# A change to a kernel

A Trainium2 kernel in raw Bass. Each change is traced through the code before it is run; then its result is given, and at the end why.

## The inputs

From the reference program:

~~~python
D_MODEL = 1024
BATCH = 1
SEQ = 256
DEPTH = 2
CHUNK = 64
HEAD_DIM = 64
BLOCK_Q = 128
EPS = 1e-6
A_HEADS = 8
A_KV_HEADS = 2
WINDOW = 128
WINDOW_CHUNKS = WINDOW // CHUNK
B_HEADS = 8
C_HEADS = 8
N_BRANCHES = 3
A_Q = A_HEADS * HEAD_DIM
A_KV = A_KV_HEADS * HEAD_DIM
B_W = B_HEADS * HEAD_DIM
C_W = C_HEADS * HEAD_DIM
IN_SIZES = (A_Q, A_KV, A_KV, B_W, B_W, B_W, B_HEADS, C_W, C_W, C_W, N_BRANCHES * D_MODEL)
IN_COLS = sum(IN_SIZES)
FORGET_OFF = A_Q + 2 * A_KV + 3 * B_W
PEER_HEADS = 8
PEER_NKEYS = 128
PEER_EXPERTS = PEER_NKEYS * PEER_NKEYS
PEER_DKEY = 128
PEER_TOPK = 16
PEER_BLOCK = 128
ADA_PARTS = 6
kernel_name = "chunk_causal_hybrid_gated_mixers_peer"
_drawn_inputs = setup_inputs
def setup_inputs(seed: int = 0) -> dict:
    key = jax.random.key(seed)
    ks = jax.random.split(key, 24)
    f32 = jnp.float32
    D, L = D_MODEL, DEPTH
    def nrm(k, shape, scale):
        return jax.random.normal(k, shape, f32) * scale
    col_scale = jnp.ones((IN_COLS,), f32).at[FORGET_OFF:FORGET_OFF + B_HEADS].set(0.1)
    return {
        'x': nrm(ks[0], (BATCH, SEQ, D), 1.0),
        'c': nrm(ks[1], (BATCH, D), 1.0),
        'w_ada': nrm(ks[2], (L, D, ADA_PARTS * D), 0.5 * D ** -0.5),
        'b_ada': nrm(ks[3], (L, ADA_PARTS * D), 0.02),
        'norm1_g': 1.0 + nrm(ks[4], (L, D), 0.02),
        'w_in': nrm(ks[5], (L, D, IN_COLS), D ** -0.5) * col_scale,
        'b_gate': nrm(ks[6], (L, N_BRANCHES, D), 0.02),
        'q_norm_a': 1.0 + nrm(ks[7], (L, HEAD_DIM), 0.02),
        'k_norm_a': 1.0 + nrm(ks[8], (L, HEAD_DIM), 0.02),
        'sinks': nrm(ks[9], (L, A_HEADS), 0.5),
        'q_norm_b': 1.0 + nrm(ks[10], (L, HEAD_DIM), 0.02),
        'k_norm_b': 1.0 + nrm(ks[11], (L, HEAD_DIM), 0.02),
        'b_forget': 2.0 + 4.0 * jax.random.uniform(ks[12], (L, B_HEADS), f32),
        'w_out_a': nrm(ks[13], (L, A_Q, D), A_Q ** -0.5),
        'w_out_b': nrm(ks[14], (L, B_W, D), B_W ** -0.5),
        'w_out_c': nrm(ks[15], (L, C_W, D), C_W ** -0.5),
        'w_out': nrm(ks[16], (L, D, D), D ** -0.5),
        'norm2_g': 1.0 + nrm(ks[17], (L, D), 0.02),
        'w_query': nrm(ks[18], (L, D, PEER_HEADS * PEER_DKEY), D ** -0.5),
        'q_norm_peer': 1.0 + nrm(ks[19], (L, PEER_DKEY), 0.02),
        'sub_keys_1': nrm(ks[20], (L, PEER_HEADS, PEER_NKEYS, PEER_DKEY // 2), (PEER_DKEY // 2) ** -0.5),
        'sub_keys_2': nrm(ks[21], (L, PEER_HEADS, PEER_NKEYS, PEER_DKEY // 2), (PEER_DKEY // 2) ** -0.5),
        'expert_u': nrm(ks[22], (L, PEER_EXPERTS, D), D ** -0.5),
        'expert_v': nrm(ks[23], (L, PEER_EXPERTS, D), 0.5),
    }
def setup_inputs(seed=0):
    import zlib
    import numpy as np
    out = dict(_drawn_inputs(seed))
    spreads = {}
    factors = {'norm1_g': 5.408,
     'b_gate': 8.0,
     'q_norm_a': 8.0,
     'k_norm_a': 8.0,
     'sinks': 7.264,
     'q_norm_b': 8.0,
     'k_norm_b': 8.0,
     'norm2_g': 3.197,
     'q_norm_peer': 3.22}
    for name, (base, spread) in spreads.items():
        noise = np.random.default_rng([zlib.crc32(name.encode()), seed]).standard_normal(out[name].shape)
        drawn = base * np.exp(spread * noise) if base else spread * noise
        out[name] = jnp.asarray(drawn.astype(out[name].dtype))
    for name, factor in factors.items():
        out[name] = (out[name] * factor).astype(out[name].dtype)
    return out
~~~

## The kernel

This version passes the check below. Parts that the changes do not touch are left out, as marked.

~~~python
import concourse.bass as bass
from concourse import mybir
from contextlib import ExitStack
DEPTH, SEQ, D = 2, 256, 1024
P = 128
KC = D // P
HD = 64
HEADS = 8
EPS = 1e-6
PEER_HEADS, TOPK, NKEYS = 8, 16, 128
NEG = -1e30
N_QKV = 32
N_GATE = 3 * KC
N_BR = 12
# ... lines 15 to 41 stand in the diff
RAW = 4
SPLIT = 4
AHEAD = 3
O_GATE = N_QKV
O_BR = O_GATE + N_GATE
O_OUT = O_BR + N_BR
O_QUERY = O_OUT + N_OUT
O_PEER = O_QUERY + N_QUERY
OUTS = O_PEER + NKEYS
# ... lines 51 to 55 left out
C_ID, C_ONE, C_IOTA, C_ZERO, C_EPS, C_C = 0, 128, 256, 384, 385, 386
NCONST = 386 + KC
X_BLK, X_TRI, X_CM, X_BT = 0, 128, 256, 640
NMIX = 1024
def trunk(nc, stream, par_dram, const_dram, mix_dram, taba_dram, keys_dram, front_dram, ada_dram, x_dram, out_dram):
# ... lines 61 to 63 left out
    with ctx:
        def sb(name, shape, dt=f32):
            return ctx.enter_context(nc.sbuf_tensor(name, shape, dt))
        def sem(name):
            return ctx.enter_context(nc.semaphore(name))
# ... lines 69 to 72 left out
        mov_hi = sb("mov_hi", [P, 12, SEQ], f32r)
        mov_lo = sb("mov_lo", [P, 12, SEQ], f32r)
        w_hi = mov_hi[:, KC:KC + 4, :]
        w_lo = mov_lo[:, KC:KC + 4, :]
        const = sb("const", [P, NCONST])
        par_all = sb("par_all", [P, DEPTH, NPAR])
        par = sb("par", [P, NPAR])
        silu_c = sb("silu_c", [P, D])
        mod = sb("mod", [P, N_ADA])
        amp = sb("amp", [P, 2, KC])
        gain = sb("gain", [P, 2])
        small = sb("small", [P, 96])
        idx1T = sb("idx1T", [P, SEQ])
# ... lines 86 to 98 stand in the diff
        c_tmp, c_silu, c_col = small[:, 80:88], small[:, 88:96], const[:, C_C:C_C + KC]
        arena = sb("arena", [P, NKEYS, SEQ])
        flat = arena[:, :, :].rearrange("p a b -> p (a b)")
        used = [0]
        def part(n):
            a = flat[:, used[0]:used[0] + n]
            used[0] += n
# ... lines 106 to 115 left out
        mix = part(NMIX)
        blk, tri = mix[:, X_BLK:X_BLK + P], mix[:, X_TRI:X_TRI + P]
        cmask, btab = mix[:, X_CM:X_CM + 384], mix[:, X_BT:X_BT + 384]
        assert used[0] <= NKEYS * SEQ, used
        ada_front = flat[:, 0:ADA_FIRST * 1024].rearrange("p (t c) -> p t c", t=ADA_FIRST)
        ada_slot = [onehot_a.rearrange("p a b -> p (a b)"),
                    projT[:, VB:VB + 4, :].rearrange("p k s -> p (k s)"),
# ... lines 123 to 129 stand in the diff
        queryT = part(KC * SEQ).rearrange("p (k s) -> p k s", s=SEQ)
        score_at = used[0]
        score = part(16 * 256).rearrange("p (u c) -> p u c", u=16)
        rest = part(2 * 128).rearrange("p (r c) -> p r c", r=2)
        cand = part(256)
# ... lines 135 to 140 left out
        assert used[0] <= NKEYS * SEQ, used
        used[0] = score_at
        sq2 = part(KC * SEQ).rearrange("p (k s) -> p k s", s=SEQ)
        used[0] = keys_at
# ... lines 145 to 148 left out
        assert used[0] <= query_at
        used[0] = query_at
        pick = part(8 * 256)
        ftok = arena[:, 0:8, :].rearrange("p a b -> p (a b)").rearrange("p (b c) -> p b c", b=2)
        fl = sq[0:HEADS, 0:4, :]
        pj = [ctx.enter_context(nc.psum_tensor(f"pj{i}", [P, 512], f32)) for i in range(2)]
        wk = ctx.enter_context(nc.psum_tensor("wk", [P, 6, 512], f32))
        wkf = wk[:, :, :].rearrange("p b c -> p (b c)")
# ... lines 157 to 162 stand in the diff
        c_exp = sem("c_exp")
        c_ready = sem("c_ready")
        c_spread = sem("c_spread")
        c_row = sem("c_row")
        front_loaded = [sem(f"front_loaded{i}") for i in range(4)]
        ada_loaded = [sem(f"ada_loaded{i}") for i in range(ADA_SLOTS)]
        late_loaded = [sem(f"late_loaded{i}") for i in range(LATE_SLOTS)]
        ada_used = sem("ada_used")
        late_used = sem("late_used")
        raw_loaded = [sem(f"raw_loaded{i}") for i in range(RAW)]
        hi_done = sem("hi_done")
        lo_done = sem("lo_done")
        tile_done = sem("tile_done")
        out_free = sem("out_free")
# ... lines 177 to 222 left out
        s_ready = sem("s_ready")
        s_copied = sem("s_copied")
        g_arg = sem("g_arg")
        g_exp = sem("g_exp")
        route_ready = sem("route_ready")
# ... lines 228 to 239 stand in the diff
        f_tok2 = sem("f_tok2")
        f_tr = sem("f_tr")
        stored = sem("stored")
        waits_met = sem("waits_met")
        act_step = sem("act_step")
        dve_step = sem("dve_step")
        def wait_alone(eng, s, value):
            eng.wait_ge(s, value)
            eng.sem_inc(waits_met, 1)
        block = ctx.enter_context(nc.Block())
        @block.sync
        def _(sp):
            sp.dma_start(const[:, :], const_dram).then_inc(c_loaded, 16)
            sp.dma_start(x[:, :, :], x_dram).then_inc(setup_loaded, 16)
            sp.dma_start(par_all[:, :, :], par_dram).then_inc(setup_loaded, 16)
            for j in range(AHEAD):
                sp.dma_start(raw[j][:, :], stream[j]).then_inc(raw_loaded[j], 16)
            for j in range(4):
                f = slice(j * ADA_FIRST // 4, (j + 1) * ADA_FIRST // 4)
                sp.dma_start(ada_front[:, f, :], front_dram[:, f, :]).then_inc(front_loaded[j], 16)
            for j in range(AHEAD, RAW):
                sp.dma_start(raw[j][:, :], stream[j]).then_inc(raw_loaded[j], 16)
            with sp.Fori(0, DEPTH) as l:
                L0 = l * TILES
                def refill(t, j):
                    sp.wait_ge(lo_done, t + 1)
                    sp.dma_start(raw[j % RAW][:, :], stream[t + RAW]).then_inc(raw_loaded[j % RAW], 16)
                def refills(first, last):
                    with sp.Fori(0, (last - first) // RAW) as i:
                        for j in range(RAW):
                            refill(L0 + i * RAW + (first + j), first + j)
# ... lines 271 to 273 left out
                wait_alone(sp, arena_free, l + 1)
                refills(0, N_QKV)
                sp.dma_start(mix, mix_dram).then_inc(tables, 16)
                sp.dma_start(taba, taba_dram).then_inc(tables, 16)
                modulation(0)
                for j in range(N_GATE):
                    if j == AHEAD:
                        sp.wait_ge(vtr, 2 * l + 2)
                        modulation(1)
                        modulation(2)
                    refill(L0 + (T_GATE + j), j)
                    if j >= AHEAD:
                        sp.wait_ge(ada_used, l * ADA_QKV + (j - AHEAD + 1))
                        modulation(j - AHEAD + ADA_SLOTS)
                refills(T_BR, T_OUT)
                for j in range(AHEAD):
                    refill(L0 + (T_OUT + j), j)
                sp.wait_ge(keys_free, l + 1)
# ... lines 292 to 298 stand in the diff
                    for j in range(12):
                        k = (2, 3, 0, 1)[j // 3]
                        if j % 3 == 0 and not (last and k < 2):
# ... lines 302 to 316 stand in the diff
                sp.wait_ge(raw_loaded[j], (DEPTH * TILES // RAW + 1) * 16)
            sp.wait_ge(stored, 16)
        @block.gpsimd
        def _(pool):
# ... lines 321 to 326 stand in the diff
                act.wait_ge(raw_loaded[j % RAW], 16 + load_count(t, j))
                act.wait_ge(tile_done, t + 1)
                nc.scalar.activation(hi[j % SPLIT][:, :], raw[j % RAW][:, :], ACT.Copy).then_inc(hi_done, 1)
            def load_count(t, j):
                return (t - (j % RAW)) * (16 // RAW)
            nc.scalar.preload_act_table_set("natural_log_exp_and_others")
            act.wait_ge(c_loaded, 16)
            nc.scalar.activation(c_tmp, c_col, ACT.Exp, scale=-1.0).then_inc(c_exp, 1)
            act.wait_ge(c_spread, 1)
            nc.scalar.activation(silu_c[:, :], wkf[:, 2048:3072], ACT.Copy).then_inc(c_row, 1)
            for j in range(AHEAD):
                head(j, j)
            act.wait_ge(setup_loaded, 32)
            with act.Fori(0, DEPTH) as l:
# ... lines 341 to 347 left out
                def norm(n, sq):
                    act.wait_ge(ss_ready, 2 * l + n + 1)
                    link(nc.scalar.activation(rstd, wk[:, 0, 0:SEQ], ACT.Ln, bias=eps, scale=1.0 / D))
                    nc.scalar.activation(rstd, rstd, ACT.Exp, scale=-0.5).then_inc(rstd_ready, 1)
                    for k in range(KC):
                        shift = (MS1, MS2)[n] + k
                        act.wait_ge(h_ready, l * H_READY + ((0, H_2)[n] + k + 1))
                        nc.scalar.activation(mov_hi[:, k, :], sq[:, k, :], ACT.Identity,
                                             bias=mod[:, shift:shift + 1]).then_inc(h_hi, 1)
# ... lines 357 to 361 left out
                with act.Fori(0, N_QKV // 4) as i:
                    for j in range(4):
                        t = L0 + i * 4 + j
                        head(t + AHEAD, j + AHEAD)
                        act.wait_ge(tile_done, t + 1 + SPLIT)
                        nc.scalar.activation(projT[:, bass.ds(i * 4 + j, 1), :].squeeze(1), pj[j % 2][:, 0:SEQ],
                                             ACT.Copy).then_inc(out_free, 1)
                def gate(n):
                    t = L0 + (T_GATE + n)
                    head(t + AHEAD, n + AHEAD)
                    act.wait_ge(tile_done, t + 1 + SPLIT)
                    nc.scalar.activation(projT[:, N_QKV + n, :], pj[n % 2][:, 0:SEQ], ACT.Identity,
                                         bias=par[:, PBG + n:PBG + n + 1]).then_inc(out_free, 1)
# ... lines 375 to 378 left out
                act.wait_ge(out_free, l * OUTS + (O_GATE + 2))
# ... lines 380 to 393 left out
                for br, (first, between) in enumerate(((4, {1: [5], 5: [6], 7: [7]}),
# ... lines 395 to 397 left out
                    for h in range(HEADS):
                        for b, (c0, c1) in enumerate(((0, 128), (128, 384))):
                            e = nc.scalar.activation(prob[:, h, c0:c1], prob[:, h, c0:c1], ACT.Exp,
                                                     bias=negm[:, b * 8 + h:b * 8 + h + 1],
# ... lines 402 to 433 left out
                act.wait_ge(out_free, l * OUTS + (O_BR + 2))
# ... lines 435 to 439 left out
                for k in range(KC):
                    act.wait_ge(br_add, l * N_BR + (2 * N_BR // 3 + k // 2 + 1))
                    nc.scalar.activation(mov_hi[:, k, :], merged[:, k, :], ACT.Copy).then_inc(h_hi, 1)
                nc.scalar.preload_act_table_set("natural_log_exp_and_others")
                with act.Fori(0, N_OUT // 4) as i:
                    for j in range(4):
                        head(L0 + i * 4 + (T_OUT + AHEAD + j), j + AHEAD)
                        act.wait_ge(out_free, l * OUTS + i * 4 + (O_OUT + 3 + j))
# ... lines 448 to 451 left out
                with act.Fori(0, N_QUERY // 4) as i:
                    for j in range(4):
                        t = L0 + i * 4 + (T_QUERY + j)
                        head(t + AHEAD, j + AHEAD)
                        act.wait_ge(tile_done, t + 1 + SPLIT)
                        nc.scalar.activation(queryT[:, bass.ds(i * 4 + j, 1), :].squeeze(1), pj[j % 2][:, 0:SEQ],
                                             ACT.Copy).then_inc(out_free, 1)
                act.wait_ge(out_free, l * OUTS + (O_PEER + 2))
# ... lines 460 to 464 left out
                nc.scalar.activation(sqf, sqf, ACT.Exp, scale=-0.5).then_inc(q_rr, 1)
# ... lines 466 to 472 left out
                def early_group(i, j, ahead=True):
                    t = L0 + i * 4 + (T_PEER + j)
                    if ahead:
                        head(t + AHEAD, j + AHEAD)
                    act.wait_ge(tile_done, t + 1 + SPLIT)
                    nc.scalar.activation(arena[:, bass.ds(i * 4 + j, 1), :].squeeze(1), pj[j % 2][:, 0:SEQ],
                                         ACT.Gelu_apprx_tanh).then_inc(out_free, 1)
                for j in range(4):
                    early_group(l * 0, j, j >= 2)
                with act.Fori(1, EXP_AT // 4) as i:
                    for j in range(4):
                        early_group(i, j)
                nc.scalar.preload_act_table_set("natural_log_exp_and_others")
                act.wait_ge(g_arg, l + 1)
                nc.scalar.activation(top_s, top_s, ACT.Exp).then_inc(g_exp, 1)
                nc.scalar.preload_act_table(ACT.Gelu_apprx_tanh)
                with act.Fori(EXP_AT // 4, EARLY // 4) as i:
# ... lines 490 to 543 stand in the diff
                w_heads(NKEYS - 1, 3)
                for j in range(1, 4):
                    head(t + j + AHEAD, j + AHEAD)
                act.wait_ge(tile_done, L0 + TILES + SPLIT)
                for e in range(2):
                    nc.scalar.activation(ftok[:, 1, e * 512:(e + 1) * 512], wk[:, 4 + e, :], ACT.Copy)\
                        .then_inc(f_tok2, 1)
        @block.vector
        def _(dve):
# ... lines 553 to 557 left out
            def rest_of(t, j):
                dve.wait_ge(hi_done, t + 1)
                nc.vector.tensor_tensor(lo[j % SPLIT][:, :], raw[j % RAW][:, :], hi[j % SPLIT][:, :].bitcast(f32),
                                        ALU.subtract).then_inc(lo_done, 1)
            def modulate(tile, col, used):
                nc.vector.scalar_tensor_tensor(tile, tile, 1.0, silu_c[:, :], ALU.mult, ALU.mult, accum_out=col)\
                    .then_inc(used, 1)
# ... lines 565 to 568 left out
            nc.vector.tensor_tensor(c_silu, c_col, c_tmp, ALU.mult).then_inc(c_ready, 1)
            dve.sem_inc(arena_free, 1)
# ... lines 571 to 573 left out
            dve.sem_inc(x_ready, KC)
# ... lines 575 to 579 left out
            with dve.Fori(0, DEPTH) as l:
# ... lines 581 to 587 left out
                def norm(n, sq):
                    def scaled(k):
                        nc.vector.scalar_tensor_tensor(sq[:, k, :], x[:, k, :], amp[:, n, k:k + 1], rstd, ALU.mult,
                                                       ALU.mult).then_inc(h_ready, 1)
# ... lines 592 to 854 left out
                assert early[0] <= EXP_AT
                split_early(EXP_AT - early[0])
# ... lines 857 to 859 left out
                nc.vector.tensor_tensor(top_s, top_s, gr.unsqueeze(2).to_broadcast([P, 16, 16]),
                                        ALU.mult).then_inc(route_ready, 1)
                split_early(ROUTE_AT - early[0])
                for n, dst in enumerate((idx1T, idx2T, gateT)):
                    for b in range(2):
                        dve.wait_ge(route_tr, 6 * l + 2 * n + b + 1)
# ... lines 866 to 927 stand in the diff
                rest_of(t + AHEAD, AHEAD)
                w_rests(NKEYS - 1, 3, NKEYS)
                for j in range(1, 4):
                    rest_of(t + j + AHEAD, j + AHEAD)
                dve.wait_ge(late_used, (l + 1) * ADA_LATE + ADA_FIRST)
                link(nc.vector.tensor_tensor(mod[:, MG2:MS1], mod[:, MG2:MS1], par[:, MG2:MS1], ALU.add))
                dve.wait_ge(tile_done, L0 + TILES + SPLIT)
                for e in range(2):
                    nc.vector.tensor_copy(ftok[:, 0, e * 512:(e + 1) * 512], wk[:, 2 + e, :]).then_inc(f_tok, 1)
                for k in range(KC):
                    if k % 2 == 0:
                        dve.wait_ge(f_tr, 4 * l + k // 2 + 1)
                    nc.vector.scalar_tensor_tensor(
                        x[:, k, :], wk[:, F_BANK[k // 2], (k % 2) * SEQ:(k % 2 + 1) * SEQ],
                        mod[:, MG2 + k:MG2 + k + 1], x[:, k, :], ALU.mult, ALU.add).then_inc(x_ready, 1)
                dve.wait_ge(x_ready, l * KC + 2 * KC)
                dve.sem_inc(arena_free, 1)
        @block.tensor
        def _(pe):
            def product(out, w_h, w_l, m_h, m_l, first, last):
                pe.matmul(out, w_h, m_h, start=first, stop=False)
                pe.matmul(out, w_h, m_l, start=False, stop=False)
                return pe.matmul(out, w_l, m_h, start=False, stop=last)
            def chunk(j, k):
# ... lines 952 to 959 stand in the diff
                last = pe.matmul(wkf[:, 2048 + k * P:2048 + (k + 1) * P], c_silu[:, k:k + 1].to_broadcast([P, P]), ident,
                                 start=True, stop=True)
            last.then_inc(c_spread, 1)
            with pe.Fori(0, DEPTH) as l:
                L0 = l * TILES
                def squares(n, sq, k):
                    pe.wait_ge(sq_ready, 2 * KC * l + (n * KC + k + 1))
                    last = pe.matmul(wk[:, 0, 0:SEQ], ones, sq[:, k, :], start=k == 0, stop=k == KC - 1)
                    if k == KC - 1:
                        last.then_inc(ss_ready, 1)
                def project(t, j, o, bank, chunks=None):
                    pe.wait_ge(lo_done, t + 1)
                    pe.wait_ge(out_free, l * OUTS + o + 1)
                    for k in range(KC):
                        if chunks is not None:
                            pe.wait_ge(mov_ready, l * M_READY + (chunks + k + 1))
                        last = product(pj[bank][:, 0:SEQ], *chunk(j, k), mov_hi[:, k, :], mov_lo[:, k, :],
                                       k == 0, k == KC - 1)
                    return last
# ... lines 979 to 981 left out
                with pe.Fori(0, N_QKV // 8) as i:
                    for j in range(8):
                        project(L0 + i * 8 + j, j, i * 8 + j, j % 2, None if j else 0).then_inc(tile_done, 1)
                def gate(n):
                    project(L0 + (T_GATE + n), n, O_GATE + n, n % 2).then_inc(tile_done, 1)
                pe.wait_ge(out_free, l * OUTS + (O_GATE + 2))
                for b in range(2):
                    for n, t in enumerate(V_TILES):
                        c = b * 1536 + n * P
                        last = pe.transpose(wkf[:, c:c + P], projT[:, t, b * P:(b + 1) * P], ident)
                    last.then_inc(vtr, 1)
                pe.wait_ge(tables, 32 * l + 32)
                for g, (t0, n) in enumerate(((QA, 5), (QB, 8))):
# ... lines 995 to 1000 left out
                    for k in range(n):
                        last = pe.matmul(wkf[:, k * SEQ:(k + 1) * SEQ], blk, (sq, merged)[g][:, k, :], start=True, stop=True)
                    last.then_inc(qk_ss, 1)
# ... lines 1004 to 1006 left out
                for br in range(2):
# ... lines 1008 to 1010 left out
                    def scores(h):
# ... lines 1012 to 1022 left out
                        for q0, nk, c0 in ((0, P, 0), (P, 2 * P, P)):
                            last = pe.matmul(s[:, c0:c0 + nk], q[:, q0:q0 + P], k[:, 0:nk], start=True, stop=br == 0)
                            if br:
                                last = pe.matmul(s[:, c0:c0 + nk], hot, fl[:, 3, 0:nk], start=False, stop=True)
                        last.then_inc(score_ready, 1)
                    def turn(h):
# ... lines 1029 to 1032 left out
                        for c in range(3):
                            last = pe.transpose(wk[:, h % 2, c * P:(c + 1) * P], prob[:, h, c * P:(c + 1) * P], ident)
# ... lines 1035 to 1107 left out
                for n in range(6):
                    br, b = n // 2, n % 2
                    for c in range(4):
                        last = pe.transpose(wk[:, n, c * P:(c + 1) * P], ytok[:, b, br, c * P:(c + 1) * P], ident)
                    last.then_inc(ytr, 1)
                for n in range(N_BR):
                    br, j = n // 4, n % 4
                    pe.wait_ge(mov_ready, l * M_READY + (M_MIX + 2 * br + 2))
                    pe.wait_ge(lo_done, L0 + (T_BR + n + 1))
                    pe.wait_ge(out_free, l * OUTS + (O_BR + n + 1))
                    for o in range(2):
                        for k in range(4):
                            last = product(pj[j % 2][:, o * SEQ:(o + 1) * SEQ], *chunk(j, 4 * o + k),
                                           mov_hi[:, br * 4 + k, :], mov_lo[:, br * 4 + k, :], k == 0, k == 3)
                    last.then_inc(tile_done, 1)
                for k in range(N_OUT):
                    project(L0 + (T_OUT + k), k, O_OUT + k, k % 2, None if k else M_MERGED).then_inc(tile_done, 1)
# ... lines 1125 to 1128 left out
                with pe.Fori(0, N_QUERY // 4) as i:
                    for j in range(4):
                        project(L0 + i * 4 + (T_QUERY + j), j, i * 4 + (O_QUERY + j), j % 2,
                                None if j else M_2).then_inc(tile_done, 1)
                pe.wait_ge(rstd_ready, 2 * l + 2)
                def early_tile(j):
                    project(L0 + (T_PEER + j), j, O_PEER + j, j % 2).then_inc(tile_done, 1)
                early_tile(0)
                pe.wait_ge(q_sq, l + 1)
                for k in range(KC):
                    last = pe.matmul(wkf[:, k * SEQ:(k + 1) * SEQ], ones, sq2[:, k, :], start=True, stop=True)
                last.then_inc(q_ss, 1)
# ... lines 1141 to 1143 left out
                for u in range(16):
# ... lines 1145 to 1147 left out
                    pe.matmul(wk[:, (u // 2) % 6, (u % 2) * 256:(u % 2 + 1) * 256], queryT[:, h, b * P:(b + 1) * P],
# ... lines 1149 to 1151 left out
                with pe.Fori(1, ROUTE_AT // 4) as i:
                    for j in range(4):
                        project(L0 + i * 4 + (T_PEER + j), j, i * 4 + (O_PEER + j), j % 2).then_inc(tile_done, 1)
                pe.wait_ge(route_ready, l + 1)
                pe.wait_ge(s_copied, 8 * l + 8)
                tsf = top_s.rearrange("p u k -> p (u k)")
                for n, src in enumerate((idx_tok[:, 0, :], idx_tok[:, 1, :], tsf)):
                    for b in range(2):
                        pe.transpose(wk[:, 2 * n + b, 0:P], src[:, b * P:(b + 1) * P], ident).then_inc(route_tr, 1)
# ... lines 1161 to 1178 stand in the diff
                    for b in range(2):
# ... lines 1180 to 1201 stand in the diff
                        pe.wait_ge(f_tok2, 2 * l + (k // 4 + 1))
                    for b in range(2):
                        c = (k % 2) * SEQ + b * P
                        last = pe.transpose(wk[:, F_BANK[k // 2], c:c + P], ftok[:, b, k * P:(k + 1) * P], ident)
                    if k % 2:
                        last.then_inc(f_tr, 1)
# ... lines 1208 to 1210 left out
def _lay_out(np, i):
    qh = [h for t in range(4) for h in (t, t + 4)]
    tiles = []
    for l in range(DEPTH):
        w = i["w_in"][l]
        cut = np.split(w, [512, 640, 768, 1280, 1792, 2304, 2312, 2824, 3336, 3848], axis=1)
        qa, ka, va, qb, kb, vb, fb, qc, kc, vc, gates = cut
        qa = qa.reshape(D, 8, HD)[:, qh].reshape(D, 512)
        fb = np.concatenate([fb, np.zeros((D, P - 8), fb.dtype)], 1)
        blank = np.zeros((D, P), w.dtype)
        tiles.append(_rows(np.concatenate([qa, ka, va, qb, kb, vb, fb, qc, kc, vc, blank], 1)))
        tiles.append(_rows(gates))
        for b in "abc":
            wo = i["w_out_" + b][l]
            t = wo.reshape(4, P, 4, 2, P).transpose(2, 1, 3, 0, 4)
            tiles.append(t.reshape(4, P, 1024))
        tiles.append(_rows(i["w_out"][l]))
# ... lines 1228 to 1237 stand in the diff
    ada = np.concatenate([ada[ADA_FIRST:], np.zeros((ADA_FIRST, P, 1024), ada.dtype)])
    par = np.zeros((P, DEPTH, NPAR), np.float32)
    for l in range(DEPTH):
        q = par[:, l]
        q[:, PB_ADA:PB_ADA + 48] = np.roll(i["b_ada"][l].reshape(48, P).T, -ADA_FIRST, axis=1)
# ... lines 1243 to 1245 left out
        for c, n in ((PQA, "q_norm_a"), (PKA, "k_norm_a"), (PQB, "q_norm_b"), (PKB, "k_norm_b")):
            q[:, c] = np.concatenate([i[n][l], i[n][l]])
# ... lines 1248 to 1250 left out
    r = np.arange(P)
    const = np.zeros((P, NCONST), np.float32)
    const[:, C_ID:C_ID + P] = np.eye(P)
    const[:, C_ONE:C_ONE + P] = 1
    mix = np.zeros((P, NMIX), np.float32)
# ... lines 1256 to 1258 left out
    before = (r[:, None] < r[None]).astype(np.float32)
# ... lines 1260 to 1263 left out
    chunk = r // 64
# ... lines 1265 to 1291 left out
~~~

## The check

Each version is built for the chip and then run in the instruction-level simulator with its race detector on. The run must end, and the outputs must be finite and agree with the reference within bounds. A version can fail by a data race, a semaphore race, a deadlock, NaN or inf, wrong values, a read of memory that it has not written, or a refusal by the build. The simulator fills memory that was never written with NaN and refuses most reads of bytes that still belong to an earlier tile.

## Change 1, to the kernel above

~~~diff
--- before.py
+++ after.py
@@ -15,27 +15,30 @@
 N_OUT = KC
 N_QUERY = KC
 N_PEER = 2 * NKEYS
-EARLY = 88
-EXP_AT = EARLY - 8
-ROUTE_AT = EARLY - 4
-BOTH = NKEYS - EARLY
+EARLY = 96
+SCRATCH_AT = 88
+EXP_AT = 80
+ROUTE_AT = 84
+STEPS = NKEYS - EARLY
+QUADS = SEQ // 4
+STEP_TOK = SEQ // STEPS
 T_GATE = N_QKV
 T_BR = T_GATE + N_GATE
 T_OUT = T_BR + N_BR
 T_QUERY = T_OUT + N_OUT
 T_PEER = T_QUERY + N_QUERY
-T_BOTH = T_PEER + EARLY
-T_DOWN = T_BOTH + 2 * BOTH
+T_MIX = T_PEER + EARLY
+T_DOWN = T_PEER + NKEYS
 TILES = T_PEER + N_PEER
-assert TILES == T_DOWN + EARLY
+assert TILES == T_DOWN + NKEYS and STEP_TOK == 8
 N_ADA = 6 * KC
 ADA_FIRST = 2 * KC
 ADA_QKV = 3 * KC
 ADA_LATE = 3 * KC
 ADA_SLOTS = 3
 LATE_SLOTS = 4
+LATE_AT = 32
 MG1, MS2, MC2, MG2, MS1, MC1 = (KC * n for n in range(6))
-HOT_B = 3 * SEQ // 16
 H_2, H_READY = KC, 2 * KC
 HI_MERGED, HI_2, HI_READY = KC, 2 * KC, 3 * KC
 M_MIX, M_MERGED, M_2, M_READY = KC, KC + 6, 2 * KC + 6, 3 * KC + 6
@@ -86,13 +89,11 @@
         idx2T = sb("idx2T", [P, SEQ])
         gateT = sb("gateT", [P, SEQ])
         onehot_a = sb("onehot_a", [P, 8, NKEYS])
-        onehot_b = w_hi.rearrange("p a b -> p (a b)").rearrange("p (r i) -> p r i", r=8)
-        act_g = onehot_a[:, 0:4, :].rearrange("p a b -> p (a b)").rearrange("p (r s) -> p r s", r=2)
-        rstd = act_g[:, 0, :]
+        onehot_b = [w.rearrange("p a b -> p (a b)").rearrange("p (r i) -> p r i", r=8) for w in (w_hi, w_lo)]
+        rstd = onehot_a[:, 0:2, :].rearrange("p a b -> p (a b)")
         ident = const[:, C_ID:C_ID + P]
         ones = const[:, C_ONE:C_ONE + P]
         iota = const[:, C_IOTA:C_IOTA + P]
-        zero = const[:, C_ZERO:C_ZERO + 1].to_broadcast([P, P])
         eps = const[:, C_EPS:C_EPS + 1]
         mx, negm, den, sinkd = small[:, 0:16], small[:, 16:32], small[:, 32:48], small[:, 48:64]
         rden = small[:, 64:80]
@@ -123,7 +124,7 @@
                     projT[:, VC:VC + 4, :].rearrange("p k s -> p (k s)")]
         late_slot = [arena[:, 8 + 4 * n:12 + 4 * n, :].rearrange("p a b -> p (a b)") for n in range(LATE_SLOTS)]
         stick = prob.rearrange("p h c -> p (h c)")[:, 0:8 * 384].rearrange("p (r n c) -> p r n c", r=2, n=4)
-        used[0] = EARLY * SEQ
+        used[0] = SCRATCH_AT * SEQ
         keys_at = used[0]
         skeys = part(PEER_HEADS * 256).rearrange("p (h c) -> p h c", h=PEER_HEADS)
         query_at = used[0]
@@ -157,6 +158,10 @@
         F_BANK = (2, 4, 3, 5)
         def group_of(n):
             return arena[:, n, :] if isinstance(n, int) else arena[:, bass.ds(n, 1), :].squeeze(1)
+        def step_tokens(n):
+            return arena[:, :, n * STEP_TOK:(n + 1) * STEP_TOK].rearrange("p i (q t) -> p i q t", q=2)
+        def step_weights(n):
+            return wk[:, 2 + n % 2 * 2:4 + n % 2 * 2, :].rearrange("p q (i t) -> p i q t", t=4)
         c_loaded = sem("c_loaded")
         setup_loaded = sem("setup_loaded")
         setup_step = sem("setup_step")
@@ -228,12 +233,12 @@
         route_tr = sem("route_tr")
         route_in = sem("route_in")
         hot_a = sem("hot_a")
-        hot_b = sem("hot_b")
+        hot_b = [sem("hot_b_even"), sem("hot_b_odd")]
         hot_used = sem("hot_used")
         hot_dist = sem("hot_dist")
         g_times = sem("g_times")
         g_free = sem("g_free")
-        w_made = sem("w_made")
+        act_stored = sem("act_stored")
         w_head = sem("w_head")
         w_rest = sem("w_rest")
         f_tok = sem("f_tok")
@@ -292,7 +297,7 @@
                 sp.dma_start(skeys, keys_dram[l]).then_inc(keys_in, 16)
                 for j in range(AHEAD, RAW):
                     refill(L0 + (T_OUT + j), j)
-                refills(T_OUT + RAW, T_DOWN)
+                refills(T_OUT + RAW, T_DOWN + LATE_AT)
                 def late(n, slot):
                     sp.dma_start(late_slot[slot], ada_dram[l * N_ADA + n]).then_inc(late_loaded[slot], 16)
                 def late_block(i, first, last):
@@ -302,15 +307,15 @@
                             if not (first and k >= 2):
                                 sp.wait_ge(late_used, l * ADA_LATE + i * 4 + (ADA_FIRST + (-1, 0, 1, 2)[j // 3]))
                             late(i * 4 + (ADA_QKV + 2 + j // 3), k)
-                        refill(L0 + i * 12 + (T_DOWN + j), j)
-                wait_alone(sp, w_made, (l + 1) * BOTH)
+                        refill(L0 + i * 12 + (T_DOWN + LATE_AT + j), j)
+                wait_alone(sp, w_rest, l * NKEYS + (8 + 4 * LATE_SLOTS))
                 late(ADA_QKV, 0)
                 late(ADA_QKV + 1, 1)
                 late_block(l * 0, True, False)
                 with sp.Fori(1, ADA_LATE // 4 - 1) as i:
                     late_block(i, False, False)
                 late_block(l * 0 + (ADA_LATE // 4 - 1), False, True)
-                refills(T_DOWN + 3 * ADA_LATE, TILES)
+                refills(T_DOWN + LATE_AT + 3 * ADA_LATE, TILES)
             sp.wait_ge(x_ready, (DEPTH + 1) * KC)
             sp.dma_start(out_dram, x[:, :, :]).then_inc(stored, 16)
             for j in range(RAW):
@@ -321,6 +326,15 @@
             with pool.Fori(0, DEPTH) as l:
                 wait_alone(pool, qk_done, 2 * l + 2)
                 nc.gpsimd.memset(merged, 0.0).then_inc(merged_zero, 1)
+                wait_alone(pool, route_in, 6 * l + 6)
+                for quad in range(0, QUADS, 2):
+                    if quad >= 4:
+                        pool.wait_ge(hot_used, l * QUADS + (quad - 3))
+                    for r in range(4):
+                        t = quad * 4 + r
+                        e = nc.gpsimd.tensor_scalar(onehot_b[0][:, quad % 4 * 2 + r, :], iota, idx2T[:, t:t + 1], None,
+                                                    ALU.is_equal)
+                    e.then_inc(hot_b[0], 1)
         @block.scalar
         def _(act):
             def head(t, j):
@@ -490,54 +504,50 @@
                     for j in range(4):
                         early_group(i, j)
                 act.wait_ge(route_in, 6 * l + 6)
-                def one_hot(group, q, i):
-                    slot = q % 2 * 4
-                    act.wait_ge(hot_used, l * SEQ + group * 4 + 4)
+                def one_hot(quad):
+                    slot = quad % 4 // 2 * 4
+                    if quad >= 4:
+                        act.wait_ge(hot_used, l * QUADS + (quad - 3))
                     for r in range(4):
-                        e = nc.scalar.activation(onehot_b[:, slot + r, :], iota, ACT.Abs,
-                                                 bias=idx2T[:, bass.ds(group * 4 + r, 1)], scale=-1.0)
+                        e = nc.scalar.activation(onehot_b[1][:, slot + r, :], iota, ACT.Abs,
+                                                 bias=idx2T[:, quad * 4 + r:quad * 4 + r + 1], scale=-1.0)
                     e.then_inc(hot_dist, 1)
-                    act.wait_ge(hot_dist, l * HOT_B + i * 3 + (q + 1))
-                    nc.scalar.activation(onehot_b[:, slot:slot + 4, :], onehot_b[:, slot:slot + 4, :].bitcast(f32),
-                                         ACT.Relu, bias=1.0, scale=-1.0).then_inc(hot_b, 1)
-                def copy_g(group, j):
-                    act.wait_ge(g_times, l * (SEQ // 4) + group + 1)
+                    act.wait_ge(hot_dist, l * (QUADS // 2) + (quad // 2 + 1))
+                    nc.scalar.activation(onehot_b[1][:, slot:slot + 4, :], onehot_b[1][:, slot:slot + 4, :].bitcast(f32),
+                                         ACT.Relu, bias=1.0, scale=-1.0).then_inc(hot_b[1], 1)
+                def copy_g(n):
+                    act.wait_ge(hot_used, l * QUADS + (2 * n + 2))
                     nc.scalar.activation(
-                        arena[:, EARLY:NKEYS, bass.ds(group * 4, 4)].rearrange("p i t -> p t i"),
-                        wk[:, 2 + j, :].rearrange("p (t i) -> p t i", t=4)[:, :, EARLY:NKEYS],
+                        step_tokens(n)[:, EARLY + n:NKEYS, :, :], step_weights(n)[:, EARLY + n:NKEYS, :, :],
                         ACT.Copy).then_inc(g_free, 1)
-                one_hot(l * 0, 0, l * 0)
-                one_hot(l * 0 + 1, 1, l * 0)
-                with act.Fori(0, SEQ // 16 - 1) as i:
-                    for q in range(4):
-                        if q != 1:
-                            one_hot(i * 4 + (q + 2), (q + 2) % 4, i + (q + 2) // 4)
-                        copy_g(i * 4 + q, q)
-                for q in range(4):
-                    if q == 0:
-                        one_hot(l * 0 + (SEQ // 4 - 2), 2, l * 0 + (SEQ // 16 - 1))
-                    copy_g(l * 0 + (SEQ // 4 - 4 + q), q)
+                def activate(n):
+                    act.wait_ge(tile_done, L0 + (T_MIX + n + 1 + SPLIT))
+                    met = (n + 1) * STEP_TOK
+                    if met < SEQ:
+                        nc.scalar.activation(arena[:, EARLY + n, met:SEQ], pj[n % 2][:, met:SEQ], ACT.Gelu_apprx_tanh)
+                    nc.scalar.activation(pj[n % 2][:, 0:met], pj[n % 2][:, 0:met], ACT.Gelu_apprx_tanh)\
+                        .then_inc(act_stored, 1)
+                one_hot(1)
+                for n in range(STEPS):
+                    head(L0 + (T_MIX + n + AHEAD), n + AHEAD)
+                    if n:
+                        copy_g(n - 1)
+                        activate(n - 1)
+                    if 2 * n + 3 < QUADS:
+                        one_hot(2 * n + 3)
+                copy_g(STEPS - 1)
                 def w_heads(n, s):
                     nc.scalar.activation(w_hi[:, s, :], group_of(n), ACT.Copy).then_inc(w_head, 1)
-                act.wait_ge(g_free, l * (SEQ // 4) + (SEQ // 4 + 4))
+                act.wait_ge(g_times, (l + 1) * STEPS)
                 for n in range(3):
                     w_heads(n, n)
-                with act.Fori(0, BOTH // 4) as i:
-                    for j in range(4):
-                        t = L0 + i * 8 + (T_BOTH + 2 * j)
-                        head(t + AHEAD, 2 * j + AHEAD)
-                        act.wait_ge(tile_done, t + 1 + SPLIT)
-                        nc.scalar.activation(act_g[:, j % 2, :], pj[j % 2][:, 0:SEQ], ACT.Gelu_apprx_tanh)\
-                            .then_inc(out_free, 1)
-                        w_heads(i * 4 + (j + 3), (j + 3) % 4)
-                        head(t + 1 + AHEAD, 2 * j + 1 + AHEAD)
-                act.wait_ge(w_made, (l + 1) * BOTH)
-                with act.Fori(0, EARLY // 4 - 1) as i:
+                activate(STEPS - 1)
+                with act.Fori(0, NKEYS // 4 - 1) as i:
                     for j in range(4):
                         t = L0 + i * 4 + (T_DOWN + j)
                         head(t + AHEAD, j + AHEAD)
                         act.wait_ge(tile_done, t + SPLIT)
-                        w_heads(i * 4 + (BOTH + j + 3), (j + 3) % 4)
+                        w_heads(i * 4 + (j + 3), (j + 3) % 4)
                 t = L0 + TILES - 4
                 head(t + AHEAD, AHEAD)
                 act.wait_ge(tile_done, t + SPLIT)
@@ -866,62 +876,58 @@
                         nc.vector.tensor_copy(dst[:, b * P:(b + 1) * P], wk[:, 2 * n + b, 0:P]).then_inc(route_in, 1)
                 split_early(EARLY)
                 wait_alone(dve, route_in, 6 * l + 6)
-                def one_hot(group, q):
-                    dve.wait_ge(hot_used, l * SEQ + group * 4 + 4)
-                    j = q % 2
-                    if q == 3:
-                        nc.vector.tensor_tensor(
-                            onehot_b[:, 4:8, :], iota.unsqueeze(1).to_broadcast([P, 4, NKEYS]),
-                            idx2T[:, bass.ds(group * 4, 4)].unsqueeze(2).to_broadcast([P, 4, NKEYS]),
-                            ALU.is_equal)
+                def one_hot(quad):
+                    if quad >= 2:
+                        dve.wait_ge(hot_used, l * QUADS + (quad - 1))
                     for r in range(4):
-                        nc.vector.tensor_scalar(onehot_a[:, 4 * j + r, :], iota, idx1T[:, bass.ds(group * 4 + r, 1)],
-                                                gateT[:, bass.ds(group * 4 + r, 1)], ALU.is_equal,
-                                                ALU.mult).then_inc(hot_a, 1)
-                def times_g(group, j):
-                    dve.wait_ge(hot_used, l * SEQ + group * 4 + 12)
-                    a = arena[:, 0:EARLY, bass.ds(group * 4, 4)].rearrange("p i t -> p t i")
-                    nc.vector.tensor_tensor(a, wk[:, 2 + j, :].rearrange("p (t i) -> p t i", t=4)[:, :, 0:EARLY], a,
-                                            ALU.mult).then_inc(g_times, 1)
+                        t = quad * 4 + r
+                        e = nc.vector.tensor_scalar(onehot_a[:, quad % 2 * 4 + r, :], iota, idx1T[:, t:t + 1],
+                                                    gateT[:, t:t + 1], ALU.is_equal, ALU.mult)
+                    e.then_inc(hot_a, 1)
+                def times_g(n):
+                    dve.wait_ge(hot_used, l * QUADS + (2 * n + 2))
+                    a = step_tokens(n)[:, 0:EARLY + n, :, :]
+                    nc.vector.tensor_tensor(a, step_weights(n)[:, 0:EARLY + n, :, :], a, ALU.mult).then_inc(g_times, 1)
+                def times_act(n):
+                    dve.wait_ge(act_stored, l * STEPS + (n + 1))
+                    met = (n + 1) * STEP_TOK
+                    g = arena[:, EARLY + n, 0:met]
+                    nc.vector.tensor_tensor(g, pj[n % 2][:, 0:met], g, ALU.mult).then_inc(out_free, 1)
+                one_hot(0)
+                one_hot(1)
                 dve.wait_ge(out_free, l * OUTS + (O_PEER + EARLY + 2))
-                one_hot(l * 0, 0)
-                one_hot(l * 0 + 1, 1)
-                with dve.Fori(0, SEQ // 16 - 1) as i:
-                    for q in range(4):
-                        one_hot(i * 4 + (q + 2), (q + 2) % 4)
-                        times_g(i * 4 + q, q)
-                for q in range(4):
-                    if q < 2:
-                        one_hot(l * 0 + (SEQ // 4 - 2 + q), q + 2)
-                    times_g(l * 0 + (SEQ // 4 - 4 + q), q)
+                for n in range(STEPS):
+                    if n:
+                        times_g(n - 1)
+                    rest_of(L0 + (T_MIX + n + AHEAD), n + AHEAD)
+                    if n + 1 < STEPS:
+                        one_hot(2 * n + 2)
+                    if n:
+                        times_act(n - 1)
+                    if n + 1 < STEPS:
+                        one_hot(2 * n + 3)
+                times_g(STEPS - 1)
                 def w_rests(n, s, done):
                     dve.wait_ge(w_head, l * NKEYS + done)
                     nc.vector.tensor_tensor(w_lo[:, s, :], group_of(n), w_hi[:, s, :].bitcast(f32),
                                             ALU.subtract).then_inc(w_rest, 1)
-                dve.wait_ge(g_free, l * (SEQ // 4) + (SEQ // 4 + 4))
                 for n in range(3):
                     w_rests(n, n, n + 1)
-                with dve.Fori(0, BOTH // 4) as i:
-                    for j in range(4):
-                        t = L0 + i * 8 + (T_BOTH + 2 * j)
-                        rest_of(t + AHEAD, 2 * j + AHEAD)
-                        dve.wait_ge(out_free, l * OUTS + i * 4 + (O_PEER + EARLY + j + 3))
-                        g = group_of(i * 4 + (EARLY + j))
-                        nc.vector.tensor_tensor(g, act_g[:, j % 2, :], g, ALU.mult).then_inc(w_made, 1)
-                        w_rests(i * 4 + (j + 3), (j + 3) % 4, i * 4 + (j + 4))
-                        rest_of(t + 1 + AHEAD, 2 * j + 1 + AHEAD)
-                wait_alone(dve, w_made, (l + 1) * BOTH)
+                times_act(STEPS - 1)
                 def down_group(i, j):
                     rest_of(L0 + i * 4 + (T_DOWN + j + AHEAD), j + AHEAD)
-                    w_rests(i * 4 + (BOTH + j + 3), (j + 3) % 4, i * 4 + (BOTH + j + 4))
+                    w_rests(i * 4 + (j + 3), (j + 3) % 4, i * 4 + (j + 4))
+                with dve.Fori(0, LATE_AT // 4) as i:
+                    for j in range(4):
+                        down_group(i, j)
                 with dve.Fori(0, ADA_LATE // 4) as i:
                     for j in range(12):
-                        down_group(i * 3 + j // 4, j % 4)
+                        down_group(i * 3 + (LATE_AT // 4 + j // 4), j % 4)
                         if j % 3 == 2:
                             k = j // 3
                             dve.wait_ge(late_loaded[k], l * (ADA_LATE * 4) + i * 16 + 16)
                             modulate(late_slot[k], mod[:, bass.ds(i * 4 + (MG2 + k), 1)], late_used)
-                with dve.Fori(3 * ADA_LATE // 4, EARLY // 4 - 1) as i:
+                with dve.Fori((LATE_AT + 3 * ADA_LATE) // 4, NKEYS // 4 - 1) as i:
                     for j in range(4):
                         down_group(i, j)
                 t = L0 + TILES - 4
@@ -952,8 +958,8 @@
                 return hi[j % SPLIT][:, k * P:(k + 1) * P], lo[j % SPLIT][:, k * P:(k + 1) * P]
             pe.sem_inc(tile_done, SPLIT)
             pe.sem_inc(out_free, 2)
-            pe.sem_inc(hot_used, 8)
-            pe.sem_inc(g_free, 4)
+            pe.sem_inc(g_free, 2)
+            pe.sem_inc(g_times, 2)
             pe.wait_ge(c_loaded, 16)
             pe.wait_ge(c_ready, 1)
             for k in range(KC):
@@ -1161,18 +1167,30 @@
                 for j in range(EARLY - ROUTE_AT):
                     project(L0 + (T_PEER + ROUTE_AT + j), j, O_PEER + ROUTE_AT + j, j % 2).then_inc(tile_done, 1)
                 wait_alone(pe, route_in, 6 * l + 6)
-                def tokens(i):
-                    for r in range(16):
-                        pe.wait_ge(hot_a, l * SEQ + i * 16 + (r + 1))
-                        if r % 4 == 0 and r < 12:
-                            pe.wait_ge(hot_b, l * HOT_B + i * 3 + (r // 4 + 1))
-                        if r % 4 == 0:
-                            pe.wait_ge(g_free, l * (SEQ // 4) + i * 4 + (r // 4 + 1))
-                        pe.matmul(wk[:, 2 + r // 4, (r % 4) * P:(r % 4 + 1) * P], onehot_a[:, r % 8, :],
-                                  onehot_b[:, r % 8, :].bitcast(f32), start=True, stop=True).then_inc(hot_used, 1)
-                with pe.Fori(0, SEQ // 16) as i:
-                    tokens(i)
-                def down(t, j, n, s, last_group=False):
+                def tokens(i, j, half):
+                    quad = 2 * j + half
+                    if half == 0:
+                        pe.wait_ge(g_times, l * STEPS + i * 4 + (j + 1))
+                        pe.wait_ge(g_free, l * STEPS + i * 4 + (j + 1))
+                    pe.wait_ge(hot_a, l * QUADS + i * 8 + (quad + 1))
+                    pe.wait_ge(hot_b[half], l * (QUADS // 2) + i * 4 + (j + 1))
+                    for r in range(4):
+                        last = pe.matmul(wk[:, 2 + quad % 4, :].rearrange("p (i t) -> p t i", t=4)[:, r, :],
+                                         onehot_a[:, quad % 2 * 4 + r, :],
+                                         onehot_b[half][:, quad % 4 // 2 * 4 + r, :].bitcast(f32), start=True, stop=True)
+                    last.then_inc(hot_used, 1)
+                with pe.Fori(0, STEPS // 4) as i:
+                    for j in range(4):
+                        tokens(i, j, 0)
+                        pe.wait_ge(lo_done, L0 + i * 4 + (T_MIX + j + 1))
+                        pe.wait_ge(out_free, l * OUTS + i * 4 + (O_PEER + EARLY + j + 1))
+                        for k in range(KC):
+                            if k == KC // 2:
+                                tokens(i, j, 1)
+                            last = product(pj[j % 2][:, 0:SEQ], *chunk(j, k), mov_hi[:, k, :], mov_lo[:, k, :],
+                                           k == 0, k == KC - 1)
+                        last.then_inc(tile_done, 1)
+                def down(t, j, n, s, first_group=False, last_group=False):
                     pe.wait_ge(lo_done, t + 1)
                     pe.wait_ge(w_rest, l * NKEYS + n + 1)
                     vh, vl = hi[j % SPLIT], lo[j % SPLIT]
@@ -1180,22 +1198,17 @@
                         wh, wl = w_hi[:, s, b * P:(b + 1) * P], w_lo[:, s, b * P:(b + 1) * P]
                         for e in range(2):
                             last = product(wk[:, 2 + 2 * b + e, :], wh, wl, vh[:, e * 512:(e + 1) * 512],
-                                           vl[:, e * 512:(e + 1) * 512], False, last_group)
+                                           vl[:, e * 512:(e + 1) * 512], first_group, last_group)
                     last.then_inc(tile_done, 1)
-                pe.wait_ge(g_free, l * (SEQ // 4) + (SEQ // 4 + 4))
-                for c in range(4):
-                    pe.matmul(wk[:, 2 + c, 0:256], zero, const[:, 0:256], start=True, stop=False)
-                    pe.matmul(wk[:, 2 + c, 256:512], zero, const[:, 0:256], start=False, stop=False)
-                with pe.Fori(0, BOTH // 4) as i:
-                    for j in range(4):
-                        t = L0 + i * 8 + (T_BOTH + 2 * j)
-                        project(t, 2 * j, i * 4 + (O_PEER + EARLY + j), j % 2).then_inc(tile_done, 1)
-                        down(t + 1, 2 * j + 1, i * 4 + j, j)
-                with pe.Fori(0, EARLY // 4 - 1) as i:
-                    for j in range(4):
-                        down(L0 + i * 4 + (T_DOWN + j), j, i * 4 + (BOTH + j), j)
+                pe.wait_ge(g_times, (l + 1) * STEPS + 2)
+                pe.wait_ge(g_free, (l + 1) * STEPS + 2)
                 for j in range(4):
-                    down(L0 + (TILES - 4 + j), j, NKEYS - 4 + j, j, j == 3)
+                    down(L0 + (T_DOWN + j), j, j, j, first_group=j == 0)
+                with pe.Fori(1, NKEYS // 4 - 1) as i:
+                    for j in range(4):
+                        down(L0 + i * 4 + (T_DOWN + j), j, i * 4 + j, j)
+                for j in range(4):
+                    down(L0 + (TILES - 4 + j), j, NKEYS - 4 + j, j, last_group=j == 3)
                 for k in range(KC):
                     if k % 4 == 0:
                         pe.wait_ge(f_tok, 2 * l + (k // 4 + 1))
@@ -1228,10 +1241,7 @@
         tiles.append(_rows(i["w_query"][l]))
         u = i["expert_u"][l].reshape(NKEYS, NKEYS, KC, P).transpose(1, 3, 2, 0).reshape(NKEYS, P, 1024)
         v = i["expert_v"][l].reshape(NKEYS, NKEYS, D).transpose(1, 0, 2)
-        mix = np.empty((2 * BOTH, P, 1024), u.dtype)
-        mix[0::2] = u[EARLY:]
-        mix[1::2] = v[:BOTH]
-        tiles += [u[:EARLY], mix, v[BOTH:]]
+        tiles += [u, v]
     stream = np.concatenate(tiles + [np.zeros((RAW, P, 1024), np.float32)])
     ada = i["w_ada"].transpose(0, 2, 1).reshape(DEPTH * N_ADA, P, 1024)
     front = ada[:ADA_FIRST].transpose(1, 0, 2)
~~~

### Trace

1. Hunks in order.
 - Constants: EARLY 96, SCRATCH_AT 88, EXP_AT 80, ROUTE_AT 84, STEPS 32, QUADS 64, STEP_TOK 8; T_MIX, T_DOWN, LATE_AT.
 - Buffers: `onehot_b` becomes two views, of `w_hi` and `w_lo`; `act_g` and `zero` go; `rstd` is the first 256 columns of `onehot_a`.
 - Scratch starts at arena row 88. New views `step_tokens` and `step_weights` (wk banks 2-3 or 4-5).
 - Semaphores: two `hot_b`, `act_stored`; `w_made` goes.
 - SP: refill ranges, and the late loads wait on `w_rest`.
 - Pool: even one-hots of `idx2T`.
 - ACT: odd one-hots, `copy_g`, `activate`, `w_heads`.
 - DVE: one-hots, `times_g`, `times_act`, down loop.
 - PE: start counts `g_free` 2 and `g_times` 2; tokens interleaved with projection; down.
 - Host: stream order u, then v.

2. Stream counts. T_OUT = 68, T_PEER = 84, T_MIX = 180, T_DOWN = 212, TILES = 340 = 212+128. `refills(T_OUT + RAW, T_DOWN + LATE_AT)` covers 72..244, 43 trips of 4. The late blocks cover 72 tiles to 316, then 24 remain, 6 trips. DVE's down loops do 32 + 72 + 20 groups, then 4: 128. The host's `tiles += [u, v]` matches. Closed.

3. Scratch. `skeys` takes 8 rows, 88..95; `query_at` is row 96. Early groups 88..95 overwrite rows whose score matmuls and route transposes PE has already passed. Rows 96 up are rewritten only after `act.wait_ge(route_in, 6 * l + 6)`, past the route transposes on in-order PE. The exact layout of the remaining scratch is partly left out; nothing printed contradicts this.

4. One-hot slots. Pool writes `onehot_b[0][:, quad % 4 * 2 + r, :]`: quad 0 to slots 0-3, quad 2 to 4-7, quad 4 to 0-3 after `hot_used` 1. ACT uses `quad % 4 // 2 * 4`: quad 1 at 0, 3 at 4, 5 at 0 after `hot_used` 2. PE reads the same slots. DVE's `onehot_a` slot is `quad % 2 * 4`, reuse waits quad-1, so quad 2 waits for 1. Counts per layer: `hot_used` 64, `hot_a` 64, each `hot_b` 32, `hot_dist` 32; PE's waits for i=7, j=3, half 1 are 64 and 32. Pool's four instructions carry one increment on the last; each core runs its own stream in order and the Trainium skill (GPSIMD page) says completion needs all eight cores, so the last covers the earlier three. Pool reads and writes only SBUF. Closed.

5. Does the loop lock up? At trip n, DVE's `one_hot(2n+2)` waits `hot_used` 2n+1, i.e. quad 2n, PE's first half of step n. That half needs `g_times` n+1, of which PE itself gave 2, so n-1 real: `times_g(n-2)`, issued at trip n-1. `g_free` likewise. It needs `hot_a` 2n+1, from trip n-1, and Pool's quad. The projection needs `out_free` O_PEER+96+n+1, with 2 given: `times_act(n-2)`, also trip n-1. The second half needs quad 2n+1, from trip n-1 on both DVE and ACT. `head(T_MIX+n+3)` needs tile T_MIX+n-1 and its `raw_loaded`, whose refill waits for `lo_done` of that same tile. Trips 0, 1, 15 and 31 fit; no cycle.

6. Triangular split of the arena. Step m's tokens are 8m..8m+7. `times_g(m)` takes rows 0..95+m; `copy_g(m)` rows 96+m..127; disjoint. Row 96+n receives activations for tokens from 8(n+1) in `activate(n)`, and weights for earlier tokens by `copy_g(0..n)`, issued earlier on ACT. `times_act(n)` waits `act_stored`, so it sees both. `times_g(m)` reads row 95+m, written by `activate(m-1)`; DVE passed `times_act(m-1)` at the previous trip. For n = 31, met = 256 and no arena write is issued. The coverage is right.

7. PSUM reuse by PE. Step n writes banks 2-3 for even n, 4-5 for odd; the waits require step n-2 to be evacuated by both readers. The strided output stays in one bank per matmul, and each matmul is a complete group. PE itself is kept off banks being read.

8. Are the two readers kept off each other? `copy_g(n)` and `times_g(n)` have the identical wait, `hot_used, l * QUADS + (2 * n + 2)`. Both then read `step_weights(n)`, the same two banks on all 128 partitions, differing only in columns. For n = 0 DVE reads rows 0..95 of banks 2-3 and ACT rows 96..127 of the same banks. The replaced `copy_g` had `act.wait_ge(g_times, l * (SEQ // 4) + group + 1)`, which put ACT after DVE; that wait is gone. No other edge orders ACT's copy against DVE's multiply of the same step. The Trainium skill's PSUM page states that a ScalarE read with a VectorE read of one bank and quadrant raises the collision even at disjoint columns. This is an open PSUM bank conflict, possible from step 0.

9. The hand-over to the down phase. `w_heads(0, 0)` on ACT reads all 256 tokens of arena row 0, after `act.wait_ge(g_times, (l + 1) * STEPS)`. For l = 0 this is 32. But `pe.sem_inc(g_times, 2)` was issued at the start, so 32 is reached after 30 real steps, `times_g(0..29)`. Does something else order ACT after `times_g(30)` and `times_g(31)`? ACT's previous instruction is `copy_g(31)`, waiting `hot_used` 64, which is PE's increment and the very event that releases `times_g(31)`. `activate(31)` comes after the heads and waits on tiles. So nothing makes ACT wait for `times_g(31)`, which reads and writes rows 0..126, tokens 248..255, with row 0 included.

10. Size of that window. `copy_g(31)` covers one row, 8 elements per partition; `times_g(31)` covers 127 × 8 = 1016 elements from PSUM. ACT reaches `w_heads(0)` while DVE is still multiplying, or before. The PE waits, by contrast, are `(l + 1) * STEPS + 2` for both semaphores, which count the two given increments. ACT's lacks the +2. It is an unordered read against a write in `arena`, at each layer. A stale w_hi would not by itself matter to the hi+lo sum except that w_lo takes the difference later; the race stands regardless.

11. Remaining places. Overwriting `w_hi` and `w_lo` after step 31 is safe against the one-hot reads: `copy_g(31)` waited `hot_used` 64. DVE's `w_rests` follow `w_head`, so their reads of `w_hi` are ordered after ACT's writes. Late loads to rows 8..23 wait `w_rest` 24, after both readers of those rows. `down` starts each of banks 2-5 with `first_group` on group 0 and needs no zero matmuls.

12. Weighing. Counts, slots and loop order hold, and no deadlock appears. At least two faults remain, both of these unordered accesses: ACT and DVE reading one wk bank with no edge (step 8, earliest), and ACT's `w_heads` reading arena row 0 against DVE's last `times_g` (steps 9-10), which no schedule orders. Even if the check ignored a read against a read in PSUM, the second is an ordinary read-write race. The forecast is a data race.

Verdict before the run: it fails with a data race (chance of passing: 5 in 100).

### Result

The version failed with a data race.

~~~text
PsumBankConflict: PSUM bank conflict (core 0): Activation READ(wk) and the earlier DVE READ(wk) both use PSUM bank 4, partitions 0-31, and nothing orders them: the earlier instruction is DVE instruction #756 and engine Activation is only synchronized with DVE instructions through #746.
Prior Instruction I-5201 : DVE TensorTensor wait:S[hot_used]>=R[DVE_tmp_5193] out=[dt.float32@arena_set:[[32768, 128], [256, 96], [1, 8]]] in=[dt.float32@wk_set+1024:[[3072, 128], [4, 96], [512, 2], [1, 4]], dt.float32@arena_set:[[32768, 128], [256, 96], [1, 8]]] op=AluOpType.mult  update:S[g_times]++1
Current Instruction I-2583 : ACT Activation wait:S[hot_used]>=R[Activation_tmp_2580] out=[dt.float32@arena_set+24576:[[32768, 128], [256, 32], [1, 8]]] in=[dt.float32@wk_set+1408:[[3072, 128], [4, 32], [512, 2], [1, 4]], 0, 1, 0] func=ActivationFunctionType.Copy  update:S[g_free]++1
~~~

## Trying a fix

Step 8 found it. ACT instruction I-2583 is `copy_g(0)` (arena offset 24576 = row 96); DVE's I-5201 is `times_g(0)`. Both wait on `hot_used` and read the same step-0 weights. The repair restores `g_times`, counting the two given increments, and mends step 9's head wait likewise.

~~~diff
--- before.py
+++ after.py
@@ -517,5 +517,5 @@
                                          ACT.Relu, bias=1.0, scale=-1.0).then_inc(hot_b[1], 1)
                 def copy_g(n):
-                    act.wait_ge(hot_used, l * QUADS + (2 * n + 2))
+                    act.wait_ge(g_times, l * STEPS + (n + 3))
                     nc.scalar.activation(
                         step_tokens(n)[:, EARLY + n:NKEYS, :, :], step_weights(n)[:, EARLY + n:NKEYS, :, :],
@@ -539,5 +539,5 @@
                 def w_heads(n, s):
                     nc.scalar.activation(w_hi[:, s, :], group_of(n), ACT.Copy).then_inc(w_head, 1)
-                act.wait_ge(g_times, (l + 1) * STEPS)
+                act.wait_ge(g_times, (l + 1) * STEPS + 2)
                 for n in range(3):
                     w_heads(n, n)
~~~

`times_g(n)` brings `g_times` to `l * STEPS + n + 3`, so ACT reads after DVE, and PE's `hot_used` edge is kept through DVE. DVE issues `times_g(n - 1)` first in trip n, and it needs nothing from ACT's trip n, so no cycle forms. The final count is `(l + 1) * STEPS + 2`, which both waits can reach. The remaining risk is a fault hidden behind the first, likely in left-out scratch lines; a pass is expected. Chance of passing: 84 in 100.

The patched version passed the check.

The pass confirms that ordering `copy_g(n)` after `times_g(n)` clears the reported conflict and closes no cycle in the simulator; the patched version was not run on a chip. It cures the fault and gives up only the overlap of the two reads of one step. The head wait's `+ 2` corrects its count but was not tested alone: `copy_g(31)`, earlier on ACT, already waits for that value.

## Why change 1 failed

The deciding rule is in the Trainium skill's PSUM page: two engines on one bank and quadrant must be ordered, reads included, even at disjoint columns. The earlier kernel's `copy_g` waited on `g_times`, which put ACT behind DVE. That page measured ScalarE reading beside VectorE on trn2: `PSUM_COLLISION` on 20 of 20 executes and mostly wrong data. A chip would be harmed whenever the reads overlap, which the shared release invites.

The trace in hindsight. The forecast was right, and step 8 decided it, naming the two accesses, step 0 and the dropped `g_times` wait. Step 3 rested partly on left-out scratch layout and says so. Step 10 plays down a stale `w_hi` wrongly: `product` leaves out the product of the two low parts, which is sound only while `w_lo` is a small remainder, and a stale `w_hi` would make it large.

The result settles step 12's doubt whether a read against a read counts: it does. It does not test the second fault of steps 9 and 10, but the code supports it: for `l` = 0, a `g_times` of 32 with 2 given increments covers only 30 `times_g` calls before `w_heads(0, 0)` reads arena row 0. The patched version lacks that fault. Its `copy_g(31)` waits for 34, which is 32 real calls, and `w_heads` follows it on ACT, so the corrected wait before the heads is no longer needed there.

To carry over. When two engines access one PSUM bank in the same 32-partition quadrant, check that a chain of waits, direct or through another engine, orders the two accesses, even where both are reads of disjoint columns. Count any increments given at the start into every wait on that semaphore.
